# A change to a kernel

A Trainium2 kernel in raw Bass. Each change is traced through the code before it is run; then its result is given, and at the end why.

## The inputs

From the reference program:

~~~python
D_MODEL = 1024
BATCH = 1
SEQ = 2048
DEPTH = 1
CHUNK = 64
Q_BLOCK = 128
MLA_HEADS = 8
QK_NOPE_DIM = 64
QK_ROPE_DIM = 32
V_HEAD_DIM = 64
Q_LORA_RANK = 256
KV_LORA_RANK = 128
ROPE_THETA = 10000.0
ATTN_WIDTH = MLA_HEADS * V_HEAD_DIM
CONV_GROUPS = 8
CONV_DIM = D_MODEL // 2
CONV_WIDTH = 3
MIX_WIDTH = ATTN_WIDTH + CONV_DIM
IN_SIZES = (Q_LORA_RANK, KV_LORA_RANK, QK_ROPE_DIM, CONV_DIM, CONV_DIM, CONV_DIM)
IN_COLS = sum(IN_SIZES)
IN_OFFSETS = tuple(int(v) for v in np.cumsum(IN_SIZES)[:-1])
N_GROUPS = 4
EXPERTS_PER_GROUP = 8
N_EXPERTS = N_GROUPS * EXPERTS_PER_GROUP
TOP_K = 2
D_EXPERT = 256
DISPATCH_BLOCK = 128
N_MOD = 6
RMS_EPS = 1e-6
NEG_INF = -1e30
kernel_name = 'hymba_mla_shortconv_hmoe_adaln_block'
~~~

The reference program's inputs, by name, type and shape:

~~~text
x: float32 [1, 2048, 1024]
c: float32 [1, 1024]
positions: int32 [1, 2048]
w_ada: float32 [1, 1024, 6144]
b_ada: float32 [1, 6144]
norm1_g: float32 [1, 1024]
w_in: float32 [1, 1024, 1952]
q_norm_g: float32 [1, 256]
kv_norm_g: float32 [1, 128]
w_uq: float32 [1, 256, 768]
w_uk: float32 [1, 128, 512]
w_uv: float32 [1, 128, 512]
conv_w: float32 [1, 3, 512]
conv_b: float32 [1, 512]
attn_out_g: float32 [1, 512]
conv_out_g: float32 [1, 512]
w_out: float32 [1, 1024, 1024]
norm2_g: float32 [1, 1024]
w_router_group: float32 [1, 1024, 4]
b_router_group: float32 [1, 4]
w_router_expert: float32 [1, 1024, 32]
b_router_expert: float32 [1, 32]
w_exp_gate: float32 [1, 32, 1024, 256]
w_exp_up: float32 [1, 32, 1024, 256]
w_exp_down: float32 [1, 32, 256, 1024]
final_g: float32 [1024]
~~~

## The kernel

This version passes the check below. Parts that the changes do not touch are left out, as marked.

~~~python
import math
from contextlib import ExitStack
import numpy as np
import concourse.bass as bass
from concourse import mybir
P = 128
F32 = mybir.dt.float32
F32R = mybir.dt.float32r
BF16 = mybir.dt.bfloat16
I32 = mybir.dt.int32
ALU = mybir.AluOpType
ACT = mybir.ActivationFunctionType
AX = mybir.AxisListType
D = 1024
KD = D // P
S = 2048
NT = S // P
# ... lines 18 to 32 left out
NEXP = 32
NGRP = 4
# ... lines 35 to 37 left out
CAP = 192
CAPB = CAP - P
ROUNDS = -(-S // CAP)
MARKS = 6
EPS = 1e-6
BIG = 1e30
SM = 1.0 / math.sqrt(QKD)
C_ID, C_ONE, C_TRI, C_FOLD = 0, 128, 256, 384
C_FREQ, C_TURN, C_PHASE, C_SIGN, C_PART = 448, 449, 450, 451, 452
C_SLOT, C_EXP, C_GRP, C_RND = 456, 648, 680, 684
C_DUMP = 696
# ... lines 49 to 83 left out
class Steps:
    def __init__(self, eng, sem):
        self.eng, self.sem, self.count, self.last = eng, sem, {}, None
        self.it, self.per, self.base = None, {}, {}
    def __call__(self, ins, sem=None):
        sem = sem or self.sem
        ins.then_inc(sem, 1)
        self.count[sem.name] = self.count.get(sem.name, 0) + 1
        self.last = sem
    def wait(self):
        if self.last is not None:
            n = self.count[self.last.name]
            self.eng.wait_ge(self.last, n if self.it is None else self.it * self.per[self.last.name] + n)
    def enter(self, it, per):
        self.it, self.per, self.base, self.last = it, {s.name: n for s, n in per.items()}, dict(self.count), None
# ... lines 99 to 104 left out
        self.it, self.last = None, None
def hold(eng, sem, value, passed):
    eng.wait_ge(sem, value)
    eng.sem_inc(passed, 1)
# ... lines 109 to 126 left out
LATE_W = 4 * D // LATE
# ... lines 128 to 131 left out
def project(nc, T, st):
    with ExitStack() as ctx:
        sb = lambda name, shape, dt=F32: ctx.enter_context(nc.sbuf_tensor(name, shape, dt))
        sem = lambda name: st["done_sems"].append(ctx.enter_context(nc.semaphore(name))) or st["done_sems"][-1]
        cst, cols, modc, csil, g1row, g2row, fgrow, cs, qn, kvn, KR, mix_dram, mod_dram = (st[k] for k in (
# ... lines 137 to 156 left out
        bank = ctx.enter_context(nc.psum_tensor("pbank", [P, 8, 512], F32))
# ... lines 158 to 171 left out
        dve_step = sem("dve_step0")
        block = ctx.enter_context(nc.Block())
# ... lines 174 to 193 left out
        def _(sp):
# ... lines 195 to 215 left out
            for dst, src in small:
                sp.dma_start(dst, src).then_inc(ld_small, 16)
# ... lines 218 to 234 left out
            for w, name, more in ((wuk, "w_uk", 1), (wuv, "w_uv", 2)):
                src = T[name].rearrange("l p n -> p (l n)")
                sp.dma_start(w[:, 0:HEADS * NOPE], src).then_inc(ld_up, 16)
                sp.dma_start(w[:, HEADS * NOPE:], src[:, 0:more * NOPE]).then_inc(ld_up, 16)
# ... lines 239 to 257 left out
        def _(po):
            def load_half(h, j):
                first, ks = 2 * D + h * LATE_W, slice(j * KD // 2, (j + 1) * KD // 2)
                po.dma_start(wmod[:, ks], w_ada[:, ks, first:first + LATE_W]).then_inc(ld_wmod[j], 16)
            po.wait_ge(silu_done, 1)
            for j in range(2):
                load_half(0, j)
            def half_taken(i):
                h, j = i // 2, i % 2
                po.wait_ge(half_used, i + 1)
                if h + 1 < LATE:
                    load_half(h + 1, j)
                if j:
                    to = h * LATE_W
                    po.dma_start(mod_dram[:, to // 512, to % 512:to % 512 + LATE_W], macc[:, h % 2]
                                 ).then_inc(mod_stored[h % 2], 16)
            def rest(n, k):
                po.wait_ge(hi_done, n * KD + k + 1)
                po.tensor_tensor(hlo[:, n % 2, k], hf[:, k % 2], hhi[:, n % 2, k].bitcast(F32), ALU.subtract
                                 ).then_inc(lo_done, 1)
            for n in range(NG):
                for s in range(SLICES):
                    if n + 1 < NG and 0 <= s - TURN_AFTER - 1 < KD:
                        rest(n + 1, s - TURN_AFTER - 1)
                    for i in HALVES_AT.get(n * SLICES + s, ()):
                        half_taken(i)
            for j in range(2):
                po.wait_ge(mod_stored[j], 16 * LATE // 2)
        @block.tensor
        def _(pe):
# ... lines 288 to 348 left out
        def _(ve):
# ... lines 350 to 417 left out
            def late_half(h, j):
# ... lines 419 to 422 left out
                for k in range(j * KD // 2, (j + 1) * KD // 2):
                    V.wait()
                    last = half_used if (k + 1) % (KD // 2) == 0 else None
# ... lines 426 to 494 left out
        def _(act):
# ... lines 496 to 578 left out
GQ = 4
# ... lines 580 to 586 left out
TILE_END = [CHUNK_OF.index((i, i // GQ)) for i in range(NT)]
# ... lines 588 to 600 left out
def attend(nc, T, st):
    with ExitStack() as ctx:
        sb = lambda name, shape, dt=F32: ctx.enter_context(nc.sbuf_tensor(name, shape, dt))
        sem = lambda name: ctx.enter_context(nc.semaphore(name))
        cst, cols, cs, qn, kvn, KR, mix_dram = (st[k] for k in (
# ... lines 606 to 617 left out
        bank = ctx.enter_context(nc.psum_tensor("tbank", [P, 8, 512], F32))
# ... lines 619 to 629 left out
        dve_step, passed_pool = sem("dve_step2"), st["passed_pool"]
        block = ctx.enter_context(nc.Block())
# ... lines 632 to 644 left out
        def _(sp):
            for k in range(2):
                sp.dma_start(qf[QKD:QKD + 1 + GQ, k], T["consts"][QKD:QKD + 1 + GQ, C_ROWS + k * 512:C_ROWS + (k + 1) * 512]
                             ).then_inc(ld_rows, 16)
            sp.sem_inc(stored[0], 16)
            sp.sem_inc(out_done, 1)
            sp.sem_inc(divided, 2)
            for s in st["done_sems"]:
                sp.sem_clear(s)
            with sp.Fori(0, HEADS // 2) as hp:
                for b in range(2):
                    for g in range(GROUPS):
                        sp.wait_ge(divided, hp * 2 * GROUPS + (b * GROUPS + g + 4))
                        sp.dma_start(mix_dram[VD * b:VD * (b + 1), bass.ds(hp, 1), g * 512:(g + 1) * 512],
                                     on[:, (g + 1) % 2:(g + 1) % 2 + 1]).then_inc(stored[(g + 1) % 2], 16)
            sp.wait_ge(stored[0], 16 * (HEADS * GROUPS // 2 + 1))
            sp.wait_ge(stored[1], 16 * HEADS * GROUPS // 2)
        @block.tensor
        def _(pe):
# ... lines 664 to 735 left out
            with pe.Fori(0, HEADS // 2) as hp:
                for b in range(2):
                    head = hp * 2 + b
                    nxt = hp * 2 + (b + 1)
                    def value(m):
# ... lines 741 to 750 left out
                        last = kt == GQ * (g + 1) - 1
# ... lines 752 to 790 left out
        def _(ve):
# ... lines 792 to 799 left out
            def part(c, b, head):
                n = c // 2
                at = slice(n * 512, (n + 1) * 512)
                if c % 2 == 0:
                    ve.wait_ge(khi_done, head * 4 + (n + 1))
                    W(ve.tensor_tensor(Klo[0:NOPE, b, at], made[0:NOPE], Khi[0:NOPE, b, at].bitcast(F32),
                                       ALU.subtract), made_dve)
# ... lines 807 to 815 left out
            def maximum(chunk, seq):
                i, n = CHUNK_OF[chunk]
                last = chunk == TILE_END[i]
                w = key_cols(i, n)
                ve.wait_ge(plain_done, seq + 1)
                if last:
                    W(ve.memset(plain[0:64, chunk % 2, w - 64:w], -BIG))
                    W.wait()
                W(ve.tensor_reduce(cmax[:, i % 2, n:n + 1], plain[:, chunk % 2, 0:w], AX.X, ALU.max), plain_read)
                if last:
# ... lines 826 to 838 left out
            def rope_low(b):
                ve.wait_ge(rope_ready, b + 1)
                W(ve.tensor_tensor(Klo[NOPE:QKD, b], KR[NOPE:QKD], Khi[NOPE:QKD, b].bitcast(F32), ALU.subtract), rope_rest)
            weights(0, 0)
            W(ve.tensor_copy(onesr[:], cst[:, C_ONE:C_ONE + P]))
            rope_low(0)
            for n in range(4):
                at = slice(n * 512, (n + 1) * 512)
                ve.wait_ge(khi_done, n + 1)
                W(ve.tensor_tensor(Klo[0:NOPE, 0, at], bank[0:NOPE, n], Khi[0:NOPE, 0, at].bitcast(F32),
                                   ALU.subtract), made_dve)
            for n in range(4):
                at = slice(n * 512, (n + 1) * 512)
# ... lines 852 to 854 left out
                W(ve.tensor_tensor(qf[0:QKD, n % 2], bank[0:QKD, 4 + n], cs[0:QKD, at], ALU.mult))
                W(ve.tensor_tensor(turned_q[NOPE:QKD], bank[QKD:P, 4 + n], cs[QKD:P, at], ALU.mult), made_dve)
# ... lines 857 to 866 left out
            with ve.Fori(0, HEADS // 2) as hp:
                W.enter(hp, {dve_step: 2 * (3 + 4 + NT + GROUPS * 4), weights_ready: 2, made_dve: 16, qf_ready: 8,
# ... lines 869 to 888 left out
        @block.scalar
        def _(act):
            A = Steps(act, exp_done)
            def part(c, b, head):
                n = c // 2
                at = slice(n * 512, (n + 1) * 512)
# ... lines 895 to 900 left out
            def copy_values(v, pair, src=made):
                act.wait_ge(vmade_done, pair * V_PARTS + (v + 1))
                A(act.activation(VV[:, v * 4:(v + 1) * 4, 0::2],
                                 src.rearrange("p (t c d) -> p t c d", c=2, d=VD), ACT.Copy), v_copied)
# ... lines 905 to 912 left out
            below = slice(QKD, QKD + 1 + GQ)
            def rope(b):
                A(act.activation(Khi[NOPE:QKD, b], KR[NOPE:QKD], ACT.Copy), rope_ready)
            def mask_rows(b, g):
                for k, parts in enumerate((Khi, Qhi)):
                    A(act.activation(parts[below, b, g * 512:(g + 1) * 512], qf[below, k], ACT.Copy), rows_act)
            rope(0)
            for n in range(4):
                at = slice(n * 512, (n + 1) * 512)
                act.wait_ge(made_done, n + 1)
                A(act.activation(Khi[0:NOPE, 0, at], bank[0:NOPE, n], ACT.Copy), khi_done)
            act.wait_ge(ld_rows, 32)
            for n in range(4):
                part(2 * n + 1, 0, 0)
                if n < V_EARLY:
                    copy_values(n, 0, bank[:, V_EARLY_BANK[n]])
# ... lines 929 to 954 left out
        @block.gpsimd
        def _(po):
            def rest(n, b, head):
                at = slice(n * 512, (n + 1) * 512)
                hold(po, qhi_done, head * 4 + (n + 1), passed_pool)
                po.tensor_tensor(Qlo[0:QKD, b, at], qf[0:QKD, n % 2], Qhi[0:QKD, b, at].bitcast(F32), ALU.subtract
                                 ).then_inc(qlo_done, 1)
            def diagonal(i, head):
                hold(po, max_ready, head * NT + (i + 1), passed_pool)
                po.tensor_scalar(diag[:, i // GQ % 2, i % GQ * P:(i % GQ + 1) * P], cst[:, C_ID:C_ID + P],
                                 nmax[:, i:i + 1], None, ALU.mult).then_inc(diag_ready, 1)
            for n in range(4):
                rest(n, 0, 0)
                if n == 0:
                    for k in (1, 3):
                        po.memset(VV[:, :, k], 1.0).then_inc(filled, 1)
                        po.wait_ge(filled, k // 2 + 1)
            po.wait_ge(qlo_done, 4)
            for i in range(MAXIMA_AHEAD):
                diagonal(i, 0)
            with po.Fori(0, HEADS // 2) as hp:
                for b in range(2):
                    for m in range(STEPS_HEAD):
                        chunk, ahead = chunk_at(m)
                        if chunk in TILE_END:
                            diagonal(TILE_END.index(chunk), hp * 2 + (b + ahead))
                        if PART_AT.get(m - QUERIES_REST_AFTER, 0) % 2:
                            rest(PART_AT[m - QUERIES_REST_AFTER] // 2, 1 - b, hp * 2 + (b + 1))
def mix(nc, T, st):
    with ExitStack() as ctx:
        sb = lambda name, shape, dt=F32: ctx.enter_context(nc.sbuf_tensor(name, shape, dt))
        sem = lambda name: ctx.enter_context(nc.semaphore(name))
        cst, cols, modc, g1row, g2row, logits, mix_dram, mod_dram, x2_dram, xs_dram = (st[k] for k in (
            "cst", "cols", "modc", "g1row", "g2row", "logits", "mix_dram", "mod_dram", "x2_dram", "xs_dram"))
# ... lines 989 to 1001 left out
        bank = ctx.enter_context(nc.psum_tensor("mbank", [P, 8, 512], F32))
        sums, logit_bank, turn = bank[:, 0, 0:2], bank[:, 1, 0:NR], bank[:, 2:4]
        product = [bank[:, 4:6], bank[:, 6:8]]
# ... lines 1005 to 1018 left out
        passed, passed_pool = st["passed"], st["passed_pool"]
        block = ctx.enter_context(nc.Block())
# ... lines 1021 to 1031 left out
        @block.sync
        def _(sp):
            def load_macc(n, part):
                sp.dma_start(macc[:, part], mod_dram[:, part]).then_inc(ld_macc[n], 16)
            def load_mixers(t, b):
                sp.dma_start(mixed[:, b], mix_dram[:, :, bass.ds(t * P, P)]).then_inc(ld_mixed[b], 16)
            def load_x(t, b):
                sp.dma_start(xin[:, b], x_rows[bass.ds(t * P, P), :]).then_inc(ld_xin[b], 16)
            def store(t, b):
                sp.wait_ge(x2_ready, t + 1)
                sp.dma_start(x2_dram[bass.ds(t * P, P), :], x2[:, b]).then_inc(st_x2[b], 16)
                sp.wait_ge(xs_ready, t + 1)
                sp.dma_start(xs_dram[bass.ds(t * P, P), :], xs[:, b]).then_inc(st_xs[b], 16)
            load_mixers(0, 0)
            w_out = T["w_out"].rearrange("l (k p) n -> p (l k) n", p=P)
            for n in range(NCH):
                sp.dma_start(wout[:, 2 * n:2 * n + 2], w_out[:, 2 * n:2 * n + 2]).then_inc(ld_wout[n], 16)
                if n == 1:
                    load_macc(0, slice(0, 2))
            load_x(0, 0)
            load_mixers(1, 1)
            load_macc(1, slice(2, 6))
            load_x(1, 1)
            load_macc(2, slice(6, 8))
            with sp.Fori(0, (NT - 2) // 2) as i:
                for b in range(2):
                    sp.wait_ge(mlo_ready, i * 2 + (b + 1))
                    sp.wait_ge(m_squared, i * 2 + (b + 1))
                    load_mixers(i * 2 + (2 + b), b)
                    sp.wait_ge(attn_added, i * 2 + (b + 1))
                    load_x(i * 2 + (2 + b), b)
                    store(i * 2 + b, b)
            store(NT - 2, 0)
            store(NT - 1, 1)
            for b in range(2):
                sp.wait_ge(st_x2[b], 16 * NT // 2)
                sp.wait_ge(st_xs[b], 16 * NT // 2)
        @block.tensor
        def _(pe):
            ident = cst[:, C_ID:C_ID + P]
            def part(h, b, done, first=False):
                for k in range(h * NCH, (h + 1) * NCH):
                    if first:
                        pe.wait_ge(wlo_ready, k + 1)
                    for j, (m, w) in enumerate(((mhi, whi), (mlo, whi), (mhi, wlo))):
# ... lines 1077 to 1080 left out
            def sum_squares(t, b):
                pe.wait_ge(m_reduced, t + 1)
                pe.wait_ge(m_mean, t)
                for h in range(2):
                    ins = pe.matmul(sums[:, h:h + 1], sqs[:, h], cst[:, C_ONE:C_ONE + 1], start=True, stop=True)
# ... lines 1086 to 1127 left out
            def modulation_rows(piece, first):
                pe.wait_ge(ld_macc[piece], 16)
                for n in range(2):
                    ins = pe.matmul(turn[:, n], cst[:, C_ONE:C_ONE + P], macc[:, first + n], start=True, stop=True)
                ins.then_inc(mod_summed, 1)
            def modulation_columns():
                pe.wait_ge(ld_macc[1], 16)
                for k in range(2 * KD):
                    ins = pe.matmul(turn[:, 0, k:k + 1], macc[:, 2 + k // 4, k % 4 * P:(k % 4 + 1) * P],
                                    cst[:, C_ONE:C_ONE + 1], start=True, stop=True)
# ... lines 1138 to 1147 left out
        @block.vector
        def _(ve):
            def reduce_squares(t, b):
                ve.wait_ge(m_squared, t + 1)
                ve.wait_ge(m_summed, t)
                ve.tensor_reduce(sqs[:].unsqueeze(3), sq[:].rearrange("p (h k) n -> p h n k", h=2), AX.X, ALU.add
# ... lines 1154 to 1188 left out
            def step(t, b):
                last = isinstance(t, int) and t == NT - 1
                if not last:
# ... lines 1192 to 1200 left out
                if not last:
# ... lines 1202 to 1208 left out
            def router_scale():
# ... lines 1210 to 1216 left out
                for k in range(KD):
                    ve.tensor_scalar(wrs[:, k], wr[:, k], modc[:, 24 + k:25 + k], None, ALU.mult)
                    ins = ve.tensor_scalar(shift[:, k], cst[:, C_ONE:C_ONE + P], modc[:, 16 + k:17 + k], None, ALU.mult)
                ins.then_inc(shift_ready, 1)
            reduce_squares(0, 0)
            for k in range(2 * NCH):
                ve.wait_ge(whi_ready, k + 1)
                ve.scalar_tensor_tensor(wlo[:, k], wout[:, k], cols[:, R_AO + k:R_AO + k + 1], whi[:, k].bitcast(F32),
                                        ALU.mult, ALU.subtract).then_inc(wlo_ready, 1)
# ... lines 1226 to 1233 left out
        @block.scalar
        def _(act):
# ... lines 1236 to 1241 left out
            def mixers_in(t, b):
                hold(act, ld_mixed[b], uses(t, b) + 16, passed)
                hold(act, conv_done, t - 1 if not isinstance(t, int) or t >= 2 else 0, passed)
# ... lines 1245 to 1254 left out
            def step(t, b):
                last = isinstance(t, int) and t == NT - 1
                if not last:
# ... lines 1258 to 1262 left out
                if not last:
# ... lines 1264 to 1274 left out
        @block.gpsimd
        def _(po):
            def step(t, b):
                hold(po, mhi_ready, t + 1, passed_pool)
                po.tensor_tensor(mlo[:, b], mixed[:, b], mhi[:, b].bitcast(F32), ALU.subtract
                                 ).then_inc(mlo_ready, 1)
            step(0, 0)
            step(1, 1)
            with po.Fori(0, (NT - 2) // 2) as i:
                for b in range(2):
                    step(i * 2 + (2 + b), b)
def route(nc, T, st):
    with ExitStack() as ctx:
        sb = lambda name, shape, dt=F32: ctx.enter_context(nc.sbuf_tensor(name, shape, dt))
        sem = lambda name: ctx.enter_context(nc.semaphore(name))
        cst, logits, gates, rank, marks, rounds = (st[k] for k in (
            "cst", "logits", "gates", "rank", "marks", "rounds"))
        g1, gexp, gcand, gone, gpen = (sb(n, [P, NT, NGRP]) for n in ("g1", "gexp", "gcand", "gone", "gpen"))
        best, pgrp, low = sb("best", [P, 2, NT, 1]), sb("pgrp", [P, NT, 1]), sb("low", [P, NT, 1])
        em, cand = sb("em", [P, NT, NEXP]), sb("cand", [P, NT, NEXP])
        pick = sb("pick", [P, NT, 2, NEXP])
        tmp = sb("tmp", [P, NT, 2, NEXP])
        both = sb("both", [P, NT * NEXP], BF16)
        trib, oneb = sb("trib", [P, P], BF16), sb("oneb", [P, P], BF16)
        dexp = sb("dexp", [P, NT, 1])
        gpart, gleft = sb("gpart", [P, 3, NT * 2], BF16), sb("gleft", [P, 2, NT * 2])
        most, need, need1 = sb("most", [P, 1]), sb("need", [P, ROUNDS]), sb("need1", [P, 1])
        bank = ctx.enter_context(nc.psum_tensor("rbank", [P, 2, 512], F32))
# ... lines 1303 to 1313 stand in the diff
            def do(ins, sem=None):
                V(ins, sem)
                V.wait()
            G, E = logits[:, :, 0:NGRP], logits[:, :, NGRP:]
            top = best[:, 0]
            do(ve.tensor_copy(trib[:], cst[:, C_TRI:C_TRI + P]))
            do(ve.tensor_copy(oneb[:], cst[:, C_ONE:C_ONE + P]))
            do(ve.tensor_reduce(top, G, AX.X, ALU.max))
            do(ve.tensor_tensor(g1[:], G, across(top, NT, NGRP), ALU.subtract), less_best)
            do(ve.tensor_tensor(gone[:], G, across(top, NT, NGRP), ALU.is_equal))
            do(ve.scalar_tensor_tensor(gcand[:], gone[:], -64.0, repeat(cst[:, C_GRP:C_GRP + NGRP], NT),
# ... lines 1325 to 1338 stand in the diff
                do(ve.tensor_tensor(cand[:], em[:], across(m, NT, NEXP), ALU.is_equal))
# ... lines 1340 to 1346 stand in the diff
               both_ready)
            do(ve.tensor_tensor(dexp[:], best[:, 1], best[:, 0], ALU.subtract), pair_less)
            ve.wait_ge(pair_exp, 1)
            do(ve.tensor_scalar(low[:], dexp[:], 1.0, None, ALU.add))
# ... lines 1351 to 1368 stand in the diff
                do(ve.tensor_tensor(tmp[:, :, k], pick[:, :, k], before, ALU.mult))
            do(ve.tensor_reduce(rank[:].rearrange("p (t k) -> p t k", k=2), tmp[:], AX.X, ALU.add))
            do(ve.tensor_reduce(most[:], bank[:, 1, 0:NEXP], AX.X, ALU.max))
            do(ve.tensor_scalar(need[:], cst[:, C_RND:C_RND + ROUNDS], most[:], None, ALU.is_lt))
            do(ve.tensor_reduce(need1[:], need[:], AX.X, ALU.add))
            do(ve.tensor_copy(rounds[:], need1[:]))
        @block.scalar
        def _(act):
            act.wait_ge(less_best, 1)
            act.activation(gexp[:], g1[:], ACT.Exp).then_inc(group_exp, 1)
            act.wait_ge(pair_less, 1)
            act.activation(dexp[:], dexp[:], ACT.Exp).then_inc(pair_exp, 1)
        @block.tensor
        def _(pe):
            pe.wait_ge(both_ready, 1)
            pe.matmul(bank[:, 0], trib[:], both[:], start=True, stop=False)
            for j in range(1, NT):
                pe.matmul(bank[:, 0, j * NEXP:], oneb[:], both[:, 0:(NT - j) * NEXP], start=False, stop=j == NT - 1)
            for t in range(NT):
                ins = pe.matmul(bank[:, 1, 0:NEXP], oneb[:], both[:, t * NEXP:(t + 1) * NEXP],
                                start=t == 0, stop=t == NT - 1)
            ins.then_inc(ranked, 1)
def experts(nc, T, st):
    with ExitStack() as ctx:
        sb = lambda name, shape, dt=F32: ctx.enter_context(nc.sbuf_tensor(name, shape, dt))
        sem = lambda name: ctx.enter_context(nc.semaphore(name))
        cst, modc, rank, marks, rounds, xs_dram, x2_dram, g2row = (st[k] for k in (
            "cst", "modc", "rank", "marks", "rounds", "xs_dram", "x2_dram", "g2row"))
        PAIRS = NEXP // 2
        inslot = sb("inslot", [P, NT * 2, CAP], BF16)
        slot_a, dest_a = sb("slot_a", [P, NEXP], I32), sb("dest_a", [P, NEXP], I32)
        slot_b, dest_b = sb("slot_b", [P, PAIRS], I32), sb("dest_b", [CAPB, NEXP], I32)
        tab_a, tab_b = sb("tab_a", [P, MARKS, NEXP]), sb("tab_b", [CAPB, MARKS, NEXP])
        tab_c = sb("tab_c", [P, 2, PAIRS])
        gate_a, gate_b = sb("gate_a", [P, NEXP]), sb("gate_b", [CAPB, NEXP])
        dump_b, row_a, row_b = sb("dump_b", [CAPB, NEXP]), sb("row_a", [P, NEXP]), sb("row_b", [CAPB, NEXP])
        ia, ib = sb("ia", [P, 2], I32), sb("ib", [P, 1], I32)
        ja, jb = sb("ja", [P, 2], I32), sb("jb", [CAPB, 2], I32)
        xa, xb = sb("xa", [P, 2, D]), sb("xb", [P, D])
        xT = sb("xTe", [P, KD, 2 * CAP])
        cols_of = (slice(0, CAP), slice(CAP, 2 * CAP))
        wg, wu, wd = sb("wg", [P, 2, KD, FE]), sb("wu", [P, 2, KD, FE]), sb("wd", [P, 2, KF, D])
        sg, aT = sb("sg", [P, KF, CAP]), sb("aT", [P, KF, CAP])
        dhi, dlo = sb("dhi", [P, 2, KF, D], F32R), sb("dlo", [P, 2, KF, D], F32R)
        ahi, alo = sb("ahi", [P, 2, KF, CAP], F32R), sb("alo", [P, 2, KF, CAP], F32R)
        ya, yb = sb("ya", [P, 2, D]), sb("yb", [CAPB, 2, D])
        bank = ctx.enter_context(nc.psum_tensor("ebank", [P, 8, 512], F32))
        turn, gate, up, outa, outb = bank[:, 0:2], bank[:, 2], bank[:, 3], bank[:, 4:6], bank[0:CAPB, 6:8]
        slots_ready, table_summed, table_ready = sem("slots_ready"), sem("table_summed"), sem("table_ready")
        idx_copied, dest_copied = sem("idx_copied"), sem("dest_copied")
        gathered_a, gathered_b = [sem("gathered_a0"), sem("gathered_a1")], sem("gathered_b")
        turned, turn_dve, turn_act = sem("xturned"), sem("turn_dve"), sem("turn_act")
        ld_gu, ld_wd = [sem("ld_gu0"), sem("ld_gu1")], [sem("ld_wd0"), sem("ld_wd1")]
        gate_done, up_done, silu_done = sem("gate_done"), sem("up_done"), sem("silu_done5")
        mlp_step = sem("mlp_step")
        down_a, down_b, ya_done, yb_done = sem("down_a"), sem("down_b"), sem("ya_done"), sem("yb_done")
        st_ya, st_yb = [sem("st_ya0"), sem("st_ya1")], [sem("st_yb0"), sem("st_yb1")]
# ... lines 1426 to 1432 stand in the diff
        @block.sync
        def _(sp):
            n_rounds = load_rounds(sp)
            wgd = T["w_exp_gate"].rearrange("l e (k p) n -> p (l e k) n", p=P)
            wud = T["w_exp_up"].rearrange("l e (k p) n -> p (l e k) n", p=P)
            wdd = T["w_exp_down"].rearrange("l e (k p) n -> p (l e k) n", p=P)
            with sp.Fori(0, n_rounds) as r:
                with sp.Fori(0, PAIRS) as ep:
                    for b in range(2):
                        sp.wait_ge(up_done, r * NEXP + ep * 2 + (b + 1))
                        sp.dma_start(wg[:, b], wgd[:, bass.ds(ep * 2 * KD + b * KD, KD), :]).then_inc(ld_gu[b], 16)
                        sp.dma_start(wu[:, b], wud[:, bass.ds(ep * 2 * KD + b * KD, KD), :]).then_inc(ld_gu[b], 16)
                        sp.wait_ge(dlo_ready, r * NEXP + ep * 2 + (b + 1))
                        sp.dma_start(wd[:, b], wdd[:, bass.ds(ep * 2 * KF + b * KF, KF), :]).then_inc(ld_wd[b], 16)
        @block.gpsimd
        def _(po):
# ... lines 1449 to 1455 left out
            def gather_even(q, r):
                hold(po, turned, r * (PAIRS * 6) + (q - 1) * 6 + (4 + 6), passed_pool)
                po.tensor_copy(ia[:, 0:1], slot_a[:, bass.ds(r * 0 + q * 2, 1)]).then_inc(idx_copied, 1)
                po.tensor_copy(ib[:], slot_b[:, bass.ds(r * 0 + q, 1)]).then_inc(idx_copied, 1)
                hold(po, idx_copied, r * (PAIRS * 3) + q * 3 + 2, passed_pool)
                fetch(xa[:, 0], ia[:, 0:1], gathered_a[0])
                fetch(xb[:], ib[:], gathered_b)
            def gather_odd(q, r):
                hold(po, turned, r * (PAIRS * 6) + (q - 1) * 6 + (6 + 6), passed_pool)
                po.tensor_copy(ia[:, 1:2], slot_a[:, bass.ds(r * 0 + q * 2 + 1, 1)]).then_inc(idx_copied, 1)
                hold(po, idx_copied, r * (PAIRS * 3) + q * 3 + 3, passed_pool)
                fetch(xa[:, 1], ia[:, 1:2], gathered_a[1])
            def scatter(q, b, r):
                hold(po, st_ya[b], r * (PAIRS * 16) + q * 16, passed_pool)
                hold(po, st_yb[b], r * (PAIRS * 16) + q * 16, passed_pool)
                po.tensor_copy(ja[:, b:b + 1], dest_a[:, bass.ds(r * 0 + q * 2 + b, 1)]).then_inc(dest_copied, 1)
                po.tensor_copy(jb[:, b:b + 1], dest_b[:, bass.ds(r * 0 + q * 2 + b, 1)]).then_inc(dest_copied, 1)
                hold(po, dest_copied, r * (NEXP * 2) + q * 4 + (b * 2 + 2), passed_pool)
                hold(po, st_ya[1 - b], r * (PAIRS * 16) + q * 16 + b * 16, passed_pool)
                hold(po, st_yb[1 - b], r * (PAIRS * 16) + q * 16 + b * 16, passed_pool)
                hold(po, ya_done, r * NEXP + q * 2 + (b + 2), passed_pool)
                put(ya[:, b], ja[:, b:b + 1], st_ya[b])
# ... lines 1478 to 1488 stand in the diff
                    gather_odd(q + 2, r)
                    scatter(q, 1, r)
                for q in (PAIRS - 2, PAIRS - 1):
                    scatter(q, 0, r)
                    scatter(q, 1, r)
            for s in (*st_ya, *st_yb):
                hold(po, s, n_rounds * (PAIRS * 16), passed_pool)
        @block.tensor
        def _(pe):
            n_rounds = load_rounds(pe)
            ident = cst[:, C_ID:C_ID + P]
            def turn_even(q, r, groups):
# ... lines 1501 to 1503 left out
                for g in groups:
                    pe.wait_ge(turn_act if g % 2 else turn_dve, r * (PAIRS * 3) + q * 3 + (1 + g // 2))
                    for j in range(2):
                        k = 2 * g + j
                        at = slice(k * P, (k + 1) * P)
# ... lines 1509 to 1519 left out
            def gate_up(q, b, r):
# ... lines 1521 to 1524 left out
                for w, out, done in ((wg, gate, gate_done), (wu, up, up_done)):
                    for f in range(KF):
                        for k in range(KD):
                            ins = pe.matmul(out[:, f * CAP:(f + 1) * CAP], w[:, b, k, f * P:(f + 1) * P],
                                            xT[:, k, cols_of[b]], start=k == 0, stop=k == KD - 1)
                    ins.then_inc(done, 1)
            def down(out, b, lo, hi, done):
                for f in range(KF):
                    for j, (a, w) in enumerate(((ahi, dhi), (alo, dhi), (ahi, dlo))):
                        for n in range(2):
                            ins = pe.matmul(out[:, n], a[:, b, f, lo:hi], w[:, b, f, n * 512:(n + 1) * 512],
                                            start=f == 0 and j == 0, stop=f == KF - 1 and j == 2)
                ins.then_inc(done, 1)
            def down_first(q, b, r):
                pe.wait_ge(mlp_step, r * (NEXP * 3) + q * 6 + (b * 3 + 6))
                pe.wait_ge(dlo_ready, r * NEXP + q * 2 + (b + 3))
                pe.wait_ge(ya_done, r * NEXP + q * 2 + (b + 1))
                down(outa, b, b * CAPB, b * CAPB + P, down_a)
            def down_rest(q, b, r):
                pe.wait_ge(yb_done, r * NEXP + q * 2 + (b + 1))
                down(outb, b, 0 if b else P, CAPB if b else CAP, down_b)
            pe.sem_inc(turned, 6)
# ... lines 1547 to 1559 stand in the diff
                turn_odd(0, r)
                with pe.Fori(0, PAIRS - 1) as q:
                    gate_up(q, 1, r)
                    turn_even(q + 1, r, (0, 1))
                    down_first(q, 0, r)
                    turn_even(q + 1, r, (2, 3))
                    down_rest(q, 0, r)
                    gate_up(q + 1, 0, r)
                    turn_odd(q + 1, r)
# ... lines 1569 to 1574 left out
        @block.vector
        def _(ve):
            n_rounds = load_rounds(ve)
            def copy_in(k, at, lo, n):
                return ve.tensor_scalar(xT[:, k, at], turn[:, 0, lo:lo + n], modc[:, 24 + k:25 + k],
                                        modc[:, 16 + k:17 + k], ALU.mult, ALU.add)
            def copy_even(q, r, g):
                ve.wait_ge(turned, r * (PAIRS * 6) + q * 6 + (g + 7))
                for j in range(2):
                    ins = copy_in(2 * g + j, slice(0, 2 * P), 2 * j * P, 2 * P)
                ins.then_inc(turn_dve, 1)
            def copy_odd(q, r):
                ve.wait_ge(turned, r * (PAIRS * 6) + q * 6 + 11)
                for j in range(4):
                    ins = copy_in(j, slice(2 * P, 3 * P), j * P, P)
                ins.then_inc(turn_dve, 1)
            def split_down(q, b, r):
                ve.wait_ge(dhi_ready, r * NEXP + q * 2 + (b + 1))
                ve.tensor_tensor(dlo[:, b], wd[:, b], dhi[:, b].bitcast(F32), ALU.subtract).then_inc(dlo_ready, 1)
            def middle(q, b, r):
# ... lines 1595 to 1598 left out
                ve.tensor_tensor(aT[:].rearrange("p f n -> p (f n)"), sg[:].rearrange("p f n -> p (f n)"),
                                 up[:, 0:KF * CAP], ALU.mult).then_inc(mlp_step, 1)
# ... lines 1601 to 1604 left out
                ve.tensor_tensor(alo[:, b], aT[:], ahi[:, b].bitcast(F32), ALU.subtract).then_inc(mlp_step, 1)
            def out_rest(q, b, r):
                ve.wait_ge(down_b, r * NEXP + q * 2 + (b + 3))
                ve.wait_ge(st_yb[b], r * (PAIRS * 16) + q * 16)
                ve.scalar_tensor_tensor(yb[:, b], outb.rearrange("p a n -> p (a n)"),
                                        gate_b[:, bass.ds(r * 0 + q * 2 + b, 1)], g2row[0:CAPB], ALU.mult, ALU.mult
                                        ).then_inc(yb_done, 1)
            def out_first(q, b, r):
                ve.wait_ge(down_a, r * NEXP + q * 2 + (b + 1))
                ve.wait_ge(st_ya[b], r * (PAIRS * 16) + q * 16)
                ve.scalar_tensor_tensor(ya[:, b], outa.rearrange("p a n -> p (a n)"),
                                        gate_a[:, bass.ds(r * 0 + q * 2 + b, 1)], g2row[:], ALU.mult, ALU.mult
                                        ).then_inc(ya_done, 1)
            ve.sem_inc(dlo_ready, 2)
            ve.sem_inc(mlp_step, 3)
            ve.sem_inc(turn_dve, 1)
            ve.sem_inc(yb_done, 1)
            ve.sem_inc(ya_done, 1)
# ... lines 1623 to 1659 stand in the diff
                    ve.tensor_tensor(row[:], row[:], in_tile, ALU.add).then_inc(dve_step, 1)
                    n += 4
                    ve.wait_ge(dve_step, r * TABLE_STEPS + n)
                    ve.scalar_tensor_tensor(dest[:], tile, float(P), row[:], ALU.mult, ALU.add
                                            ).then_inc(table_ready, 1)
                assert n == TABLE_STEPS
                copy_even(0, r, 0)
                copy_even(0, r, 2)
# ... lines 1668 to 1688 left out
        @block.scalar
        def _(act):
            n_rounds = load_rounds(act)
            def copy_in(k, at, lo, n):
                return act.activation(xT[:, k, at], turn[:, 1, lo:lo + n], ACT.Identity,
                                      scale=modc[:, 24 + k:25 + k], bias=modc[:, 16 + k:17 + k])
            def copy_even(q, r, g):
                act.wait_ge(turned, r * (PAIRS * 6) + q * 6 + (g + 7))
                for j in range(2):
                    ins = copy_in(2 * g + j, slice(0, 2 * P), 2 * j * P, 2 * P)
                ins.then_inc(turn_act, 1)
            def copy_odd(q, r):
                act.wait_ge(turned, r * (PAIRS * 6) + q * 6 + 12)
                for j in range(4):
                    ins = copy_in(4 + j, slice(2 * P, 3 * P), j * P, P)
                ins.then_inc(turn_act, 1)
            def split_down(q, b, r):
                act.wait_ge(down_b, r * NEXP + q * 2 + (b + 1))
                hold(act, ld_wd[b], r * (PAIRS * 16) + q * 16 + 16, passed)
                act.activation(dhi[:, b], wd[:, b], ACT.Copy).then_inc(dhi_ready, 1)
            def gated(q, b, r):
                act.wait_ge(gate_done, r * NEXP + q * 2 + (b + 1))
                act.wait_ge(mlp_step, r * (NEXP * 3) + q * 6 + (b * 3 + 1))
                act.activation(sg[:].rearrange("p f n -> p (f n)"), gate[:, 0:KF * CAP], ACT.Silu
# ... lines 1713 to 1730 left out
def combine(nc, T, st, out):
    with ExitStack() as ctx:
        sb = lambda name, shape, dt=F32: ctx.enter_context(nc.sbuf_tensor(name, shape, dt))
        sem = lambda name: ctx.enter_context(nc.semaphore(name))
# ... lines 1735 to 1743 left out
        block = ctx.enter_context(nc.Block())
        out_rows = out.rearrange("b s d -> (b s) d")
        @block.sync
        def _(sp):
            for i in range(NL):
                sp.dma_start(x2[:, 2 * i:2 * i + 2], x2_dram[2 * i * P:(2 * i + 2) * P, :].rearrange(
                    "(q p) d -> p q d", p=P)).then_inc(ld[i], 16)
            for t in range(NT):
                sp.wait_ge(normed, t + 1)
                sp.dma_start(out_rows[t * P:(t + 1) * P, :], res[:, t % NR]).then_inc(st_out[t % NR], 16)
            for r in range(NR):
                sp.wait_ge(st_out[r], 16 * NT // NR)
        @block.scalar
        def _(act):
            def square(t):
                if t % 2 == 0:
                    act.wait_ge(ld[t // 2], 16)
                act.wait_ge(squared, t)
                act.activation(junk[:], x2[:, t], ACT.Square, accum_out=stat[:, t, 0:1]).then_inc(squared, 1)
            square(0)
            for t in range(NT):
                if t + 1 < NT:
                    square(t + 1)
                act.wait_ge(stat_step, 2 * t + 2)
                act.activation(stat[:, t, 2:3], stat[:, t, 1:2], ACT.Sqrt).then_inc(scale, 1)
        @block.vector
        def _(ve):
            def mean(t):
                ve.wait_ge(squared, t + 1)
                ve.tensor_scalar(stat[:, t, 1:2], stat[:, t, 0:1], 1 / D, EPS, ALU.mult, ALU.add
                                 ).then_inc(stat_step, 1)
                ve.wait_ge(stat_step, 2 * t + 1)
                ve.reciprocal(stat[:, t, 1:2], stat[:, t, 1:2]).then_inc(stat_step, 1)
            mean(0)
            for t in range(NT):
                if t + 1 < NT:
                    mean(t + 1)
                ve.wait_ge(scale, t + 1)
                if t >= NR:
                    ve.wait_ge(st_out[t % NR], 16 * (t // NR))
                ve.scalar_tensor_tensor(res[:, t % NR], x2[:, t], stat[:, t, 2:3], fgrow[:], ALU.mult, ALU.mult
                                        ).then_inc(normed, 1)
def program(nc, T, out):
    with ExitStack() as whole:
# ... lines 1788 to 1791 left out
        st = {"done_sems": [], "cst": keep("cst", [P, C_SMALL]), "cols": keep("cols", [P, 96]), "modc": keep("modcol", [P, 32]),
              "csil": keep("csil", [P, KD]),
              "mod_dram": scratch("mod_dram", [P, LATE_HALVES, 512]), "g1row": keep("g1row", [P, D]), "g2row": keep("g2row", [P, D]), "fgrow": keep("fgrow", [P, D]),
              "mix_dram": scratch("mix_dram", [P, 2 * NCH, S]), "x2_dram": scratch("x2_dram", [S + 2 * CAP, D]),
              "xs_dram": scratch("xs_dram", [S, D])}
        st["passed"], st["passed_pool"] = (whole.enter_context(nc.semaphore(n)) for n in ("passed", "passed_pool"))
        with ExitStack() as mixers:
            left = tensor(mixers)
            st["cs"] = left("cs", [P, S])
            st["wuq"] = left("wuq", [P, KQ, (HEADS + 1) * QKD])
            st["wuk"], st["wuv"] = left("wuk", [P, (HEADS + 1) * NOPE]), left("wuv", [P, (HEADS + 2) * VD])
            st["qn"], st["kvn"], st["KR"] = left("qn", [P, KQ, S]), left("kvn", [P, S]), left("KR", [P, S])
# ... lines 1804 to 1807 left out
        st["gates"], st["rank"] = keep("gates", [P, NT * 2]), keep("rank", [P, NT * 2])
        st["marks"], st["rounds"] = keep("marks", [P, NT, 2, MARKS * NEXP], BF16), keep("rounds", [P, 1], I32)
# ... lines 1810 to 1815 left out
def kernel(**inputs):
# ... lines 1817 to 1821 left out
    T = {n[3:]: nc.dram_tensor(n, a.shape, mybir.dt.from_np(a.dtype), kind="ExternalInput").ap()
# ... lines 1823 to 1827 left out
~~~

## The check

Each version is built for the chip and then run in the instruction-level simulator with its race detector on. The run must end, and the outputs must be finite and agree with the reference within bounds. A version can fail by a data race, a semaphore race, a deadlock, NaN or inf, wrong values, a read of memory that it has not written, or a refusal by the build. The simulator fills memory that was never written with NaN and refuses most reads of bytes that still belong to an earlier tile. The race detector takes semaphore waits and drains, with what follows from them, as order. Queue order serves between TensorE's matmuls and transposes, except in the row-tile case below; on another engine it does not order a compute instruction's write after an earlier compute instruction's read, whatever the distance. It also counts as data races, when nothing orders them, two engines on one PSUM bank and 32-partition quadrant, reads included; two matmuls from different row tiles of one tiling mode into one bank and quadrant; and two Pool instructions in which different Q7 cores both read or both write the same 16 partitions, the cores being counted from each operand's start partition. A wait on an engine's compute instruction covers its earlier compute instructions. Most reads of SBUF or PSUM bytes last written under another tensor's name are refused, padding included.

## Change 1, to the kernel above

~~~diff
--- before.py
+++ after.py
@@ -1303,11 +1303,31 @@
         dve_step, less_best, group_exp, pair_less, pair_exp = (sem(n) for n in (
             "dve_step4", "less_best", "group_exp", "pair_less", "pair_exp"))
         both_ready, ranked = sem("both_ready"), sem("ranked")
+        picked, gates_split, marked = [sem("picked0"), sem("picked1")], sem("gates_split"), sem("marked")
         block = ctx.enter_context(nc.Block())
         def across(ap, n, k):
             return ap.to_broadcast([P, n, k])
         def repeat(ap, n):
             return ap.unsqueeze(1).to_broadcast([P, n, ap.shape[-1]])
+        def gate_marks(i, k):
+            return (marks[:, :, k, (3 + i) * NEXP:(4 + i) * NEXP], pick[:, :, k],
+                    across(gpart[:, i, k::2].unsqueeze(2), NT, NEXP), ALU.mult)
+        @block.gpsimd
+        def _(po):
+            for k in range(2):
+                po.wait_ge(picked[k], 1)
+                po.tensor_tensor(marks[:, :, k, 0:NEXP], pick[:, :, k],
+                                 cst[:, C_SLOT:C_SLOT + NT].unsqueeze(2).to_broadcast([P, NT, NEXP]), ALU.mult
+                                 ).then_inc(marked, 1)
+                po.tensor_scalar(marks[:, :, k, 2 * NEXP:3 * NEXP], pick[:, :, k], float(1 + k), None, ALU.mult
+                                 ).then_inc(marked, 1)
+                po.tensor_scalar(marks[:, :, k, NEXP:2 * NEXP], pick[:, :, k], cst[:, C_PART:C_PART + 1], None, ALU.mult
+                                 ).then_inc(marked, 1)
+            po.wait_ge(gates_split, 1)
+            for i in (1, 2):
+                for k in range(2):
+                    po.tensor_tensor(*gate_marks(i, k)).then_inc(marked, 1)
+            po.wait_ge(marked, 10)
         @block.vector
         def _(ve):
             V = Steps(ve, dve_step)
@@ -1325,14 +1345,13 @@
                                        ALU.mult, ALU.add))
             do(ve.tensor_reduce(low[:], gcand[:], AX.X, ALU.min))
             do(ve.tensor_tensor(gone[:], gcand[:], across(low[:], NT, NGRP), ALU.is_equal))
-            do(ve.tensor_scalar(gpen[:], gone[:], BIG, BIG, ALU.mult, ALU.subtract))
+            do(ve.tensor_scalar(gpen[:], gone[:], 2 * BIG, BIG, ALU.mult, ALU.subtract))
             ve.wait_ge(group_exp, 1)
             do(ve.tensor_reduce(pgrp[:], gexp[:], AX.X, ALU.add))
             do(ve.reciprocal(pgrp[:], pgrp[:]))
             in_groups = lambda ap: ap.rearrange("p t (g e) -> p t g e", g=NGRP)
             on_experts = lambda ap: ap.unsqueeze(3).to_broadcast([P, NT, NGRP, EPG])
-            do(ve.tensor_tensor(in_groups(em[:]), in_groups(E), on_experts(gone[:]), ALU.mult))
-            do(ve.tensor_tensor(in_groups(em[:]), in_groups(em[:]), on_experts(gpen[:]), ALU.add))
+            do(ve.tensor_tensor(in_groups(em[:]), in_groups(E), on_experts(gpen[:]), ALU.min))
             for k in range(2):
                 m = best[:, k]
                 do(ve.tensor_reduce(m, em[:], AX.X, ALU.max))
@@ -1340,7 +1359,7 @@
                 do(ve.scalar_tensor_tensor(cand[:], cand[:], -64.0, repeat(cst[:, C_EXP:C_EXP + NEXP], NT),
                                            ALU.mult, ALU.add))
                 do(ve.tensor_reduce(low[:], cand[:], AX.X, ALU.min))
-                do(ve.tensor_tensor(pick[:, :, k], cand[:], across(low[:], NT, NEXP), ALU.is_equal))
+                do(ve.tensor_tensor(pick[:, :, k], cand[:], across(low[:], NT, NEXP), ALU.is_equal), picked[k])
                 if k == 0:
                     do(ve.scalar_tensor_tensor(em[:], pick[:, :, 0], -3 * BIG, em[:], ALU.mult, ALU.add))
             do(ve.tensor_tensor(both[:].rearrange("p (t e) -> p t e", t=NT), pick[:, :, 0], pick[:, :, 1], ALU.add),
@@ -1351,18 +1370,12 @@
             do(ve.reciprocal(low[:], low[:]))
             do(ve.tensor_tensor(gates[:, 0::2].unsqueeze(2), low[:], pgrp[:], ALU.mult))
             do(ve.tensor_tensor(gates[:, 1::2].unsqueeze(2), gates[:, 0::2].unsqueeze(2), dexp[:], ALU.mult))
-            for k in range(2):
-                do(ve.tensor_tensor(marks[:, :, k, 0:NEXP], pick[:, :, k],
-                                    cst[:, C_SLOT:C_SLOT + NT].unsqueeze(2).to_broadcast([P, NT, NEXP]), ALU.mult))
-                do(ve.tensor_scalar(marks[:, :, k, 2 * NEXP:3 * NEXP], pick[:, :, k], float(1 + k), None, ALU.mult))
-                do(ve.tensor_scalar(marks[:, :, k, NEXP:2 * NEXP], pick[:, :, k], cst[:, C_PART:C_PART + 1], None, ALU.mult))
             for i, left in enumerate((gates, gleft[:, 0], gleft[:, 1])):
-                do(ve.tensor_copy(gpart[:, i], left if i else gates[:]))
+                do(ve.tensor_copy(gpart[:, i], left if i else gates[:]), gates_split if i == 2 else None)
                 if i < 2:
                     do(ve.tensor_tensor(gleft[:, i], left if i else gates[:], gpart[:, i], ALU.subtract))
-                for k in range(2):
-                    do(ve.tensor_tensor(marks[:, :, k, (3 + i) * NEXP:(4 + i) * NEXP], pick[:, :, k],
-                                        across(gpart[:, i, k::2].unsqueeze(2), NT, NEXP), ALU.mult))
+            for k in range(2):
+                do(ve.tensor_tensor(*gate_marks(0, k)))
             ve.wait_ge(ranked, 1)
             before = bank[:, 0].rearrange("p (t e) -> p t e", t=NT)
             for k in range(2):
@@ -1426,7 +1439,7 @@
         dhi_ready, dlo_ready = sem("dhi_ready"), sem("dlo_ready")
         dve_step, dump_ready = sem("dve_step5"), sem("dump_ready")
         passed, passed_pool = st["passed"], st["passed_pool"]
-        TABLE_STEPS = 13
+        TABLE_STEPS = 15
         block = ctx.enter_context(nc.Block())
         def load_rounds(eng):
             return eng.value_load(rounds[0:1, 0:1], min_val=1, max_val=ROUNDS)
@@ -1478,11 +1491,12 @@
                 hold(po, yb_done, r * NEXP + q * 2 + (b + 2), passed_pool)
                 put(yb[:, b], jb[:, b:b + 1], st_yb[b])
             with po.Fori(0, n_rounds) as r:
-                hold(po, table_ready, r * 4 + 4, passed_pool)
+                hold(po, table_ready, r * 4 + 2, passed_pool)
                 gather_even(0, r)
                 gather_odd(0, r)
                 gather_even(1, r)
                 gather_odd(1, r)
+                hold(po, table_ready, r * 4 + 4, passed_pool)
                 with po.Fori(0, PAIRS - 2) as q:
                     gather_even(q + 2, r)
                     scatter(q, 0, r)
@@ -1547,13 +1561,15 @@
             pe.sem_inc(up_done, 2)
             pe.sem_inc(down_b, 2)
             with pe.Fori(0, n_rounds) as r:
-                pe.wait_ge(slots_ready, r + 1)
                 pe.wait_ge(ya_done, r * NEXP + 1)
-                for out, lo, n in ((bank[:, 4, 0:MARKS * NEXP], 0, P), (bank[0:CAPB, 5, 0:MARKS * NEXP], P, CAPB),
-                                   (bank[CAPB:P, 5, 0:MARKS * NEXP], P, CAPB)):
+                pe.wait_ge(yb_done, r * NEXP + 1)
+                tokens, others = slice(0, 2 * NEXP), slice(2 * NEXP, MARKS * NEXP)
+                for first, last, b, lo, at in ((0, P, 4, 0, tokens), (0, CAPB, 5, P, tokens), (CAPB, P, 5, P, tokens),
+                                               (0, P, 6, 0, others), (0, CAPB, 7, P, others)):
+                    pe.wait_ge(slots_ready, r * 2 + (1 if b == 4 else 2))
                     for j in range(NT * 2):
-                        ins = pe.matmul(out, inslot[:, j, lo:lo + n],
-                                        marks[:, j // 2, j % 2], start=j == 0, stop=j == NT * 2 - 1)
+                        ins = pe.matmul(bank[first:last, b, at], inslot[:, j, lo:lo + last - first],
+                                        marks[:, j // 2, j % 2, at], start=j == 0, stop=j == NT * 2 - 1)
                     ins.then_inc(table_summed, 1)
                 turn_even(0, r, range(4))
                 gate_up(0, 0, r)
@@ -1623,37 +1639,47 @@
             ve.tensor_scalar(dump_b[:], cst[0:CAPB, C_DUMP:C_DUMP + NEXP], float(P), None, ALU.add
                              ).then_inc(dump_ready, 1)
             with ve.Fori(0, n_rounds) as r:
-                ve.wait_ge(table_summed, r * 3)
+                ve.wait_ge(table_summed, r * 5)
                 ve.wait_ge(dve_step, r * TABLE_STEPS)
-                ve.tensor_tensor(inslot[:], cst[:, C_SLOT:C_SLOT + CAP].unsqueeze(1).to_broadcast([P, NT * 2, CAP]),
-                                 rank[:].unsqueeze(2).to_broadcast([P, NT * 2, CAP]), ALU.is_equal
-                                 ).then_inc(slots_ready, 1)
-                ve.wait_ge(slots_ready, r + 1)
+                for lo, hi in ((0, P), (P, CAP)):
+                    ve.tensor_tensor(inslot[:, :, lo:hi],
+                                     cst[:, C_SLOT + lo:C_SLOT + hi].unsqueeze(1).to_broadcast([P, NT * 2, hi - lo]),
+                                     rank[:].unsqueeze(2).to_broadcast([P, NT * 2, hi - lo]), ALU.is_equal
+                                     ).then_inc(slots_ready, 1)
+                ve.wait_ge(slots_ready, r * 2 + 2)
                 ve.tensor_scalar(rank[:], rank[:], float(-CAP), None, ALU.add).then_inc(dve_step, 1)
                 ve.wait_ge(idx_copied, r * (PAIRS * 3))
                 ve.wait_ge(dest_copied, r * (NEXP * 2))
                 ve.wait_ge(dump_ready, 1)
                 n = 1
+                ve.wait_ge(dve_step, r * TABLE_STEPS + n)
+                ve.wait_ge(table_summed, r * 5 + 1)
+                ve.tensor_copy(tab_a[:, 0:2].rearrange("p k e -> p (k e)"), bank[:, 4, 0:2 * NEXP]).then_inc(dve_step, 1)
+                ve.wait_ge(dve_step, r * TABLE_STEPS + 2)
+                ve.scalar_tensor_tensor(slot_a[:], tab_a[:, 0], float(P), tab_a[:, 1], ALU.mult, ALU.add
+                                        ).then_inc(table_ready, 1)
+                ve.wait_ge(table_summed, r * 5 + 3)
+                for b in range(2):
+                    half = slice(b * CAPB, (b + 1) * CAPB)
+                    ve.tensor_copy(tab_c[half], bank[half, 5, 0:2 * NEXP].rearrange(
+                        "p (k q c) -> p k q c", k=2, c=2)[:, :, :, b]).then_inc(dve_step, 1)
+                ve.tensor_copy(tab_b[:, 0:2].rearrange("p k e -> p (k e)"), bank[0:CAPB, 5, 0:2 * NEXP]).then_inc(dve_step, 1)
+                ve.wait_ge(dve_step, r * TABLE_STEPS + 4)
+                ve.scalar_tensor_tensor(slot_b[:], tab_c[:, 0], float(P), tab_c[:, 1], ALU.mult, ALU.add
+                                        ).then_inc(table_ready, 1)
+                n = 5
                 for j, (tab, psum, dump, row, dest, gate) in enumerate((
-                        (tab_a, bank[:, 4], cst[:, C_DUMP:C_DUMP + NEXP], row_a, dest_a, gate_a),
-                        (tab_b, bank[0:CAPB, 5], dump_b[:], row_b, dest_b, gate_b))):
+                        (tab_a, bank[:, 6], cst[:, C_DUMP:C_DUMP + NEXP], row_a, dest_a, gate_a),
+                        (tab_b, bank[0:CAPB, 7], dump_b[:], row_b, dest_b, gate_b))):
                     tile, in_tile, mark = (tab[:, k] for k in range(3))
-                    ve.wait_ge(table_summed, r * 3 + (1 + 2 * j))
+                    ve.wait_ge(table_summed, r * 5 + (4 + j))
                     ve.wait_ge(dve_step, r * TABLE_STEPS + n)
-                    ve.tensor_copy(tab[:].rearrange("p k e -> p (k e)"), psum[:, 0:MARKS * NEXP]).then_inc(dve_step, 1)
+                    ve.tensor_copy(tab[:, 2:].rearrange("p k e -> p (k e)"), psum[:, 2 * NEXP:MARKS * NEXP]
+                                   ).then_inc(dve_step, 1)
                     n += 1
-                    if j:
-                        for b in range(2):
-                            half = slice(b * CAPB, (b + 1) * CAPB)
-                            ve.tensor_copy(tab_c[half], bank[half, 5, 0:2 * NEXP].rearrange(
-                                "p (k q c) -> p k q c", k=2, c=2)[:, :, :, b]).then_inc(dve_step, 1)
-                        n += 2
                     ve.wait_ge(dve_step, r * TABLE_STEPS + n)
                     ve.wait_ge(yb_done if j else ya_done, r * NEXP + 1)
                     ve.tensor_tensor(gate[:], tab[:, 3], tab[:, 4], ALU.add).then_inc(dve_step, 1)
-                    src = tab_c if j else tab
-                    ve.scalar_tensor_tensor((slot_b if j else slot_a)[:], src[:, 0], float(P), src[:, 1], ALU.mult,
-                                            ALU.add).then_inc(table_ready, 1)
                     ve.scalar_tensor_tensor(row[:], mark, 0.0, dump, ALU.is_equal, ALU.mult).then_inc(dve_step, 1)
                     ve.wait_ge(dve_step, r * TABLE_STEPS + (n + 2))
                     ve.tensor_tensor(gate[:], gate[:], tab[:, 5], ALU.add).then_inc(dve_step, 1)
~~~

### Trace

1. The hunks, in order.
- Route, new semaphores: `picked[0..1]`, `gates_split`, `marked`, the helper `gate_marks`, and a Pool body that writes `marks` from `pick`, `cst` and `gpart`.
- Route, router mask: `gpen` becomes `gone*2*BIG - BIG`, and `em` is one `min` instead of multiply and add.
- Route, `pick[:, :, k]` now signals `picked[k]` instead of `dve_step`.
- Route, the Vector mark loop is removed; the last `gpart` copy signals `gates_split`; Vector keeps `gate_marks(0, k)`.
- Experts, `TABLE_STEPS` 13 to 15.
- Experts Pool: first `table_ready` hold at `r*4+2`, second at `r*4+4` before the `q` loop.
- Experts PE: five table groups in banks 4, 5, 5, 6, 7, with `slots_ready` twice per round and a new `yb_done` wait.
- Experts Vector: `inslot` in two column parts; slot tables first, then destinations and gates.

2. Mask arithmetic. A chosen group has `gone` = 1, so `gpen` = 2e30 - 1e30 = 1e30; another has -1e30. `min(E, gpen)` gives E or -1e30. After the first pick, `em` at the picked expert is E - 3e30, below -1e30, so the second maximum is still found among the seven others of the group. All are finite in fp32. The result equals what the two removed instructions produced, apart from nothing that matters to the maxima.

3. Does a changed signal break `Steps`? `V(ins, picked[0])` increments `picked0` to 1, and `V.wait()` waits for `self.last` = `picked0` >= 1. The following `dve_step` count is not advanced by that instruction, and `count` is kept per semaphore name, so later waits agree. The same holds for `gates_split`, reached once at `i == 2`.

4. Pool's first trip, k=0: `po.wait_ge(picked[0], 1)`, then three writes to columns 0:32, 64:96 and 32:64 of `marks[:, :, 0]`. Vector meanwhile writes `pick[:, :, 1]`, a different half of each `pick` row, and `em` and `cand`, which Pool does not read. After k=1 there are six increments. With `i` in (1, 2) and two k each, four more: `po.wait_ge(marked, 10)` matches.

5. Are `gpart[:, 1]` and `gpart[:, 2]` written before Pool's gate marks? The signal sits on the copy to `gpart[:, 2]`; `gpart[:, 1]` was copied earlier on Vector, and a wait on an engine's compute instruction covers its earlier compute instructions. Nothing writes `gpart` or `pick` later. Vector's own `gate_marks(0, k)` writes columns 96:128, Pool's write 128:160 and 160:192: six mark columns, each with a single writer. `marks` is complete before the block ends, since Vector waits after each `do` and Pool waits for all ten.

6. Pool operand legality: `pick`, `cst`, `gpart`, `marks` are all SBUF, so the Trainium skill's ban on PSUM for GpSimd is respected. Every operand starts at partition 0 and spans 128, so each Q7 core stays on its own 16 partitions in successive instructions. The pointer scalar form of `tensor_scalar` already occurs in `diagonal`. A bf16 operand beside an fp32 one in `tensor_tensor` is converted in an fp32 path; no integer or PSUM rule touches it.

7. Count of `dve_step` in one experts round: rank 1; `tab_a[:, 0:2]` 2; `tab_c` halves 3 and 4; `tab_b[:, 0:2]` 5. For j=0: copy 6, gate 7, row 8, gate 9, row 10. For j=1: 11, then 12, 13, 14, 15. The line `n = 5` enters, each trip adds 1 + 4, giving 15, so the assertion holds. The internal wait `n + 2` is 8, then 13, each exactly the row product.

8. The wait `r * TABLE_STEPS + 4` comes after step 5 has been issued. Could step 5 meet it in place of step 4? Vector is a strict FIFO and only Vector increments `dve_step`, so reaching 4 means both `tab_c` copies are complete. `slot_b` reads `tab_c` alone, so step 5 need not be done. `tab_b[:, 0:2]` is first read at the row add of j=1, after the wait for 13.

9. PE table groups. `slots_ready` value `r*2+1` covers `inslot[:, :, 0:128]`, read by the bank 4 group; Vector may at that moment write columns 128:192, which are other bytes. The remaining groups wait for `r*2+2`. Sizes: stationary 128, 64, 64, 128, 64 columns; outputs partitions 0:128, 0:64, 64:128, 0:128, 0:64. Moving `tokens` is 64 columns, `others` 128. Output columns use the same `at`, and the readers take `0:2 * NEXP` and `2 * NEXP:MARKS * NEXP`.

10. `has_written`: the two bank 5 groups lie in quadrants 0-1 and 2-3, and the start flag clears per bank and quadrant. They run one after the other anyway. Banks 6 and 7 hold one group each, so no partial sum can be lost.

11. Bank conflicts with Vector. At `table_summed` 1 Vector reads bank 4 while PE writes bank 5. Bank 5 is read only at 3, when PE is on bank 6. Bank 6 is read at 4, PE on bank 7; bank 7 at 5, PE on banks 0-1. No bank has both at once.

12. What about the earlier users of banks 6 and 7? `outb` is read by `out_rest`, which signals `yb_done`. Initial 1 plus 32 per round makes `r*32+1` at a round's start: in round 1, 33 means the last `out_rest` is complete. The new `pe.wait_ge(yb_done, r * NEXP + 1)` closes it. It cannot starve: Vector issues all of those increments before this round's table part.

13. Reuse after the tables: `down_first(0, 0)` rewrites banks 4-5 with `ya_done` already satisfied, but it also waits for `mlp_step` at `r*96+6`, whose last increments come from `middle` on Vector, behind every table read. `down_rest` follows it into banks 6-7. That ordering covers the new bank 6 and 7 reads as well.

14. Next-round overwrites by Vector. `inslot` waits for `table_summed` `r*5`, all five groups. `rank` waits for both `slots_ready`. `tab_a` and `tab_c` had their last reads before step 15 of the prior round, covered by `dve_step` `r*15`. `dest_b` reads `tab_b` and `row_b` after step 15; the next `tab_b` write stands behind `dest_copied` `r*64`, which Pool reaches only after holding `table_ready` at 4. `slot_a` and `slot_b` overwrites wait for `idx_copied` `r*48`.

15. Pool's early hold. Increments 1 and 2 of `table_ready` are now `slot_a` and `slot_b`; 3 and 4 are `dest_a` and `dest_b`. Round 0: gathers start at 2, round 1 at 6. `gather_even(1, r)` waits for `turned`, which needs PE and the copy-ins, and Vector reaches those without anything from Pool of this round, save the gathered data. Of other engines' counts, Vector's table part waits only for PE's five groups and prior-round Pool counts. There is no cycle. The first `scatter` comes after the hold at `r*4+4`, so `dest_a` and `dest_b` are complete.

16. Lines 1668-1688 of Vector and 1569-1574 of PE are left out; steps 12 and 13 rest only on printed waits. No buffer or PSUM tile grows; four semaphores are added.

17. Weighing. No fault was met. The riskiest new access is the PE write into banks 6 and 7 at a round's start, closed by `pe.wait_ge(yb_done, r * NEXP + 1)`; next is the concurrent split of `inslot`, closed by disjoint columns. The forecast is that this version passes.

Verdict before the run: it passes the check (chance of passing: 88 in 100).

### Result

The version passed the check.

## Why change 1 passed

A near version failed with a data race:

~~~text
PsumBankConflict: PSUM bank conflict (core 0): PE WRITE(ebank) and the earlier DVE READ(ebank) both use PSUM bank 4, partitions 0-31, and nothing orders them: the earlier instruction is DVE instruction #1778 and engine PE is only synchronized with DVE instructions through #1776.
Prior Instruction I-9854 : DVE TensorCopy wait:S[table_summed]>=R[DVE_tmp_9851] out=[dt.float32@tab_a_set:[[192, 128], [1, 64]]] in=[dt.float32@ebank_set+2048:[[4096, 128], [1, 64]]]  update:S[dve_step5]++1
[cut]
~~~

From that version to this one (the hunks that bear on the fault; one other is left out):

~~~diff
--- before.py
+++ after.py
@@ -1563,7 +1563,8 @@
             with pe.Fori(0, n_rounds) as r:
                 pe.wait_ge(ya_done, r * NEXP + 1)
+                pe.wait_ge(yb_done, r * NEXP + 1)
                 tokens, others = slice(0, 2 * NEXP), slice(2 * NEXP, MARKS * NEXP)
                 for first, last, b, lo, at in ((0, P, 4, 0, tokens), (0, CAPB, 5, P, tokens), (CAPB, P, 5, P, tokens),
-                                               (0, P, 4, 0, others), (0, CAPB, 5, P, others)):
+                                               (0, P, 6, 0, others), (0, CAPB, 7, P, others)):
                     pe.wait_ge(slots_ready, r * 2 + (1 if b == 4 else 2))
                     for j in range(NT * 2):
@@ -1663,15 +1664,16 @@
                     ve.tensor_copy(tab_c[half], bank[half, 5, 0:2 * NEXP].rearrange(
                         "p (k q c) -> p k q c", k=2, c=2)[:, :, :, b]).then_inc(dve_step, 1)
+                ve.tensor_copy(tab_b[:, 0:2].rearrange("p k e -> p (k e)"), bank[0:CAPB, 5, 0:2 * NEXP]).then_inc(dve_step, 1)
                 ve.wait_ge(dve_step, r * TABLE_STEPS + 4)
                 ve.scalar_tensor_tensor(slot_b[:], tab_c[:, 0], float(P), tab_c[:, 1], ALU.mult, ALU.add
                                         ).then_inc(table_ready, 1)
-                n = 4
-                for j, (tab, psum, first, dump, row, dest, gate) in enumerate((
-                        (tab_a, bank[:, 4], 2, cst[:, C_DUMP:C_DUMP + NEXP], row_a, dest_a, gate_a),
-                        (tab_b, bank[0:CAPB, 5], 0, dump_b[:], row_b, dest_b, gate_b))):
+                n = 5
+                for j, (tab, psum, dump, row, dest, gate) in enumerate((
+                        (tab_a, bank[:, 6], cst[:, C_DUMP:C_DUMP + NEXP], row_a, dest_a, gate_a),
+                        (tab_b, bank[0:CAPB, 7], dump_b[:], row_b, dest_b, gate_b))):
                     tile, in_tile, mark = (tab[:, k] for k in range(3))
                     ve.wait_ge(table_summed, r * 5 + (4 + j))
                     ve.wait_ge(dve_step, r * TABLE_STEPS + n)
-                    ve.tensor_copy(tab[:, first:].rearrange("p k e -> p (k e)"), psum[:, first * NEXP:MARKS * NEXP]
+                    ve.tensor_copy(tab[:, 2:].rearrange("p k e -> p (k e)"), psum[:, 2 * NEXP:MARKS * NEXP]
                                    ).then_inc(dve_step, 1)
                     n += 1
~~~

The easiest place to break is a PSUM bank that Vector is still reading. After the bank 4 token group, `table_summed` reaches `r * 5 + 1` and Vector copies `bank[:, 4, 0:2 * NEXP]` into `tab_a`. PE has no wait on that copy and goes on.

In the near version the fourth group was `(0, P, 4, 0, others)`. Its only wait was `slots_ready` at `r * 2 + 1`, which was already met. The message names a PE write and the `tab_a` TensorCopy in bank 4, partitions 0-31. It does not name the PE instruction; likely it is that fourth group. Different columns do not help. The rule, from the check's text and the PSUM page, is that two engines may not use one bank and quadrant unordered. The fifth group stood likewise to the bank 5 copy of partitions 0:64 (not run).

Here `(0, P, 6, 0, others), (0, CAPB, 7, P, others)` move those groups to banks with no pending token read. `pe.wait_ge(yb_done, r * NEXP + 1)` orders them after the earlier `outb` reads. Banks 4 and 5 are next written by `down_first`, which waits for `mlp_step`. The Vector side follows: it reads `bank[:, 6]` and `bank[0:CAPB, 7]`, fills `tab_b[:, 0:2]` by its own copy, and makes 15 steps, as `TABLE_STEPS = 15` says.

The trace in hindsight. The forecast was right. Step 11 decided it by following each Vector table read against the bank that PE writes next. Steps 12 and 13 closed the reuse across rounds and by `down_first`.

Step 16 is false in "steps 12 and 13 rest only on printed waits". Step 12's 32 increments per round and step 13's place of `middle` need the calls of `out_rest` and `middle`, which are in left-out lines.

The recount holds elsewhere: 15 `dve_step` increments, five `table_summed`, two `slots_ready`, four `table_ready` and ten `marked`. The pass settles for the simulator, for the rounds that these inputs ran, the doubt that step 16 left on the unseen calls, and the early `table_ready` hold of step 15. It settles nothing about the chip.

To carry over. When a matmul group is split so that another engine reads the first part earlier, check whether the second part writes the same PSUM bank and quadrant without waiting for that read. If it moves to other banks, check the wait on their previous reader.
